# A change to a kernel

A Trainium2 kernel in Tile for eight cores. Each change is traced through the code before it is run; then its result is given, and at the end why.

## The inputs

From the reference program:

~~~python
D_MODEL = 1024
BATCH = 1
SEQ = 1024
DEPTH = 2
GRID_W = 64
RET_HEADS = 4
RET_DK = 128
RET_DV = 128
RET_CHUNK = 128
NA_HEADS = 8
NA_DH = 64
NA_KH = 8
NA_KW = 16
GQA_HEADS = 8
GQA_KV_HEADS = 2
GQA_DH = 64
Q_BLOCK = 128
ROPE_THETA = 10000.0
RMS_EPS = 1e-6
LN_EPS = 1e-5
RET_W = RET_HEADS * RET_DV
NA_W = NA_HEADS * NA_DH
GQA_W = GQA_HEADS * GQA_DH
GQA_KV_W = GQA_KV_HEADS * GQA_DH
IN_SEGMENTS = (
    ("ret_q", RET_HEADS * RET_DK, False),
    ("ret_k", RET_HEADS * RET_DK, False),
    ("ret_v", RET_W, True),
    ("ret_z", RET_W, False),
    ("na_q", NA_W, False),
    ("na_k", NA_W, False),
    ("na_v", NA_W, True),
    ("na_z", NA_W, False),
    ("gqa_q", GQA_W, False),
    ("gqa_k", GQA_KV_W, False),
    ("gqa_v", GQA_KV_W, True),
    ("gqa_z", GQA_W, False),
    ("gate_a", D_MODEL, False),
    ("gate_b", D_MODEL, False),
    ("gate_c", D_MODEL, False),
)
D_IN = sum(s for _, s, _ in IN_SEGMENTS)
~~~

The reference program's inputs, by name, type and shape, before any split over the cores:

~~~text
x: bfloat16 [1, 1024, 1024]
w_in: bfloat16 [2, 1024, 8448]
ret_theta_fwd: bfloat16 [2, 4]
ret_theta_bwd: bfloat16 [2, 4]
ret_gn_gain: bfloat16 [2, 512]
na_rpb: bfloat16 [2, 8, 15, 31]
gqa_q_norm: bfloat16 [2, 64]
gqa_k_norm: bfloat16 [2, 64]
w_branch_a: bfloat16 [2, 512, 1024]
w_branch_b: bfloat16 [2, 512, 1024]
w_branch_c: bfloat16 [2, 512, 1024]
w_out: bfloat16 [2, 1024, 1024]
ln_gain: bfloat16 [2, 1024]
ln_bias: bfloat16 [2, 1024]
~~~

## The kernel

This version passes the check below. Parts that the changes do not touch are left out, as marked.

~~~python
import contextlib
import math
import numpy as np
import concourse.bass as bass
from concourse import mybir
from concourse.libnrt import PhysicalAddress, get_dma_mask_from_physical, logical_to_physical_core_id
from concourse.masks import make_identity
from concourse.kernels.custom_comms.mesh import tile_mesh_allgather_device, tile_mesh_alltoall_device
BF = mybir.dt.bfloat16
F16 = mybir.dt.float16
F32 = mybir.dt.float32
I32 = mybir.dt.int32
ALU = mybir.AluOpType
ACTF = mybir.ActivationFunctionType
X = mybir.AxisListType.X
ET = mybir.EngineType
G8 = [list(range(8))]
ALL = ("core_a", "core_b", "hbm")
DEPTH = 2
L = 1024
D = 1024
ALPHA = (2.0 * DEPTH) ** 0.25
NEG = -1.0e30
SCR = 128.0 ** -0.5
SEG = {}
# ... lines 26 to 31 left out
NKB = [4, 4, 5, 5, 5, 5, 4, 4]
QI = [[i for i in range(8) if KB0[i] <= kb < KB0[i] + NKB[i]] for kb in range(8)]
POFF = [sum(len(QI[j]) for j in range(kb)) for kb in range(9)]
def input_shard_spec():
    return {
        "x": (None, ALL, None),
        "na_rpb": (None, ALL, None, None),
        "ret_theta_fwd": (None, ("core_a", "core_b")),
        "ret_theta_bwd": (None, ("core_a", "core_b")),
        "ret_gn_gain": (None, ("core_a", "core_b")),
    }
def _tables():
    t = np.arange(L, dtype=np.float32)
    inv = 1.0 / (10000.0 ** np.linspace(0.0, 1.0, 64, dtype=np.float32))
    ang = t[:, None] * inv[None, :]
    c, s = np.cos(ang), np.sin(ang)
    lay = lambda a: np.ascontiguousarray(a.reshape(-1, 128, a.shape[-1]).transpose(1, 0, 2)).astype(np.float32)
    half = np.zeros((2, 128, 1040), np.float32)
    for h in range(2):
        half[h, :, 0:256] = lay(c[512 * h:512 * h + 512]).reshape(128, 256)
        half[h, :, 256:512] = lay(s[512 * h:512 * h + 512]).reshape(128, 256)
        tl = np.arange(512, dtype=np.float32)
        dq = 512 - tl if h == 0 else tl + 1
        dk = 511 - tl if h == 0 else tl
        half[h, :, 528:1040] = dq[None, :]
        half[h, :, 512:516] = dk.reshape(4, 128).T
        half[h, :, 516] = h
        half[h, :, 517] = 1 - h
    n = 16
    iax = 10000.0 ** (-np.arange(n, dtype=np.float32) / n)
    row, col = np.floor(t / 64), t % 64
    a = np.concatenate([row[:, None] * iax, col[:, None] * iax], -1)
    ac, as_ = np.cos(a), np.sin(a)
    g = lay(np.concatenate([ac, ac, -as_, as_], -1))
    gk = np.zeros((8, 128, 2, 128), np.float32)
    for p in range(8):
        b = 4 * (p % 2) + 2 * ((p // 2) % 2)
        gk[p] = g[:, b:b + 2]
    q = np.arange(64)
    cs = np.clip(q - 8, 0, 48)
    k = np.arange(64)
    ok = (k[None] >= cs[:, None]) & (k[None] < cs[:, None] + 16)
    cm = np.where(ok, 0.0, NEG).astype(np.float32)
    flip = np.zeros((128, 128), np.float32)
    for p in range(128):
        flip[p, 64 * (p // 64) + 63 - p % 64] = 1.0
    cm = np.concatenate([np.concatenate([cm[::-1], cm[::-1]], 0), flip], 1)
    return half, g, gk, cm
def kernel(tc, ins, outs):
    nc = tc.nc
    pid = nc.partition_id()
    half_np, g_np, gk_np, cm_np = _tables()
    half_d = nc.inline_tensor(half_np, "t_half")
    g_d = nc.inline_tensor(g_np, "t_g")
    gk_d = nc.inline_tensor(gk_np, "t_gk")
    cm_d = nc.inline_tensor(cm_np, "t_cm")
    scr = nc.dram_tensor("rpb_scr", [15, DEPTH, 160], BF)
    w_in = ins["w_in"]
    rh = pid // 2
    kvh = pid // 4
    half = pid % 2
    mate = (pid // 2) * 2 + 1 - pid % 2
    qoff = ((pid // 2) % 2) * 2
    with contextlib.ExitStack() as es:
        P1 = es.enter_context(tc.sbuf_pool(name="const", bufs=1))
        PW = es.enter_context(tc.sbuf_pool(name="wts", bufs=1))
        PA = es.enter_context(tc.sbuf_pool(name="act", bufs=1))
        P2 = es.enter_context(tc.sbuf_pool(name="work", bufs=2))
        PSB = es.enter_context(tc.psum_pool(name="psb", bufs=4))
        PSM = es.enter_context(tc.psum_pool(name="psm", bufs=2))
        PSA = es.enter_context(tc.psum_pool(name="psa", bufs=2))
        def big():
            return PSB.tile([128, 512], F32, tag="big", name="big")
        def mm():
            return PSM.tile([128, 512], F32, tag="mm", name="mm")
        def warm(n, lhsT, rhs):
            ps = mm()
            for _ in range(n):
                nc.tensor.matmul(ps[:], lhsT=lhsT, rhs=rhs, start=True, stop=True)
        def acc(shape, dt=F32):
            return PSA.tile(shape, dt, tag="acc", name="acc")
        def load_w1(l, gate=None):
            wr = w_in[l].rearrange("(k p) c -> p k c", p=128)
            wn = PW.tile([128, 8, 128], BF, tag="wn", name="wn")
            wret = PW.tile([128, 8, 512], BF, tag="wret", name="wret")
            wkv = PW.tile([128, 8, 128], BF, tag="wkv", name="wkv")
            ws = PW.tile([128, 8, 256], BF, tag="ws", name="ws")
            def ld(dst, off, n, idx):
                nc.sync.dma_start(out=dst, in_=wr[:, :, bass.ds(idx * n + off, n)])
            def first():
                if l:
                    nc.scalar.copy(wn[0:1, 0, :].rearrange("p (j c) -> p j c", j=2)[:, :, 0:1], gate()[:, 0:2].unsqueeze(2))
                ld(wn[:, :, 0:64], SEG["nq"], 64, pid)
                ld(wn[:, :, 64:128], SEG["nk"], 64, pid)
            def second():
                if gate is not None:
                    nc.scalar.copy(wkv[0:1, 0, :].rearrange("p (j c) -> p j c", j=2)[:, :, 0:1], gate()[:, 0:2].unsqueeze(2))
                ld(wkv[:, :, 0:64], SEG["ck"], 64, kvh)
                ld(wkv[:, :, 64:128], SEG["cv"], 64, kvh)
            def fourth():
                if gate is not None:
                    nc.scalar.copy(wret[0:1, 0, :].rearrange("p (j c) -> p j c", j=4)[:, :, 0:1], gate().unsqueeze(2))
                for j, n in enumerate(("rq", "rk", "rv", "rz")):
                    ld(wret[:, :, 128 * j:128 * j + 128], SEG[n], 128, rh)
            def third():
                if gate is not None:
                    nc.scalar.copy(ws[0:1, 0, :].rearrange("p (j c) -> p j c", j=4)[:, :, 0:1], gate().unsqueeze(2))
                for j, n in enumerate(("cq", "nv", "nz", "cz")):
                    ld(ws[:, :, 64 * j:64 * j + 64], SEG[n], 64, pid)
            return (wn, wret, wkv, ws), (first, second, third, fourth)
        def load_w2(l, gate=None):
            wr = w_in[l].rearrange("(k p) c -> p k c", p=128)
            wg = PW.tile([128, 8, 3, 128], BF, tag="wg", name="wg")
            if gate is not None:
                nc.scalar.copy(wg[0:1, 0, :, 0:1], gate[0:1, 1, 7, 3, 0:3].unsqueeze(2))
            for j in range(3):
                nc.sync.dma_start(out=wg[:, :, j, :], in_=wr[:, :, bass.ds(pid * 128 + SEG["ga"] + 1024 * j, 128)])
            wxa = PW.tile([128, 4, 128], BF, tag="wxa", name="wxa")
            nc.sync.dma_start(out=wxa[:], in_=ins["w_branch_a"][l].rearrange("(h d) c -> d h c", d=128)[:, :, bass.ds(pid * 128, 128)])
            wx = [wxa]
            for n in ("w_branch_b", "w_branch_c"):
                t = PW.tile([128, 8, 128], BF, tag="wx" + n[-1], name="wx")
                for a in range(2 if gate is not None else 0):
                    nc.scalar.copy(t[64 * a:64 * a + 1, 0, 0:1], gate[64 * a:64 * a + 1, 1, 7, 3, 0:1])
                for a in range(2):
                    nc.sync.dma_start(out=t[64 * a:64 * a + 64], in_=ins[n][l].rearrange("(h d) c -> d h c", d=64)[:, :, bass.ds(pid * 128, 128)])
                wx.append(t)
            return wg, wx
        def load_wo(l, gate):
            wo = PA.tile([128, 8, 1024], BF, tag="wo", name="wo")
            nc.scalar.copy(wo[0:1].rearrange("p (q k) c -> p q k c", q=2)[:, :, 0, 0:1], gate)
            for q in range(2):
                nc.sync.dma_start(out=wo[:, 4 * q:4 * q + 4, :], in_=ins["w_out"][l][q * 512:q * 512 + 512, :].rearrange("(k p) c -> p k c", p=128))
            return wo
        def rsqrt(v, n, tag):
            y = P2.tile([128, n], F32, tag=tag + "y", name="y")
            t = P2.tile([128, n], F32, tag=tag + "t", name="t")
            nc.vector.tensor_scalar(out=y[:].bitcast(I32), in0=v.bitcast(I32), scalar1=-0.5, scalar2=1597463007.0, op0=ALU.mult, op1=ALU.add)
            for _ in range(2):
                nc.vector.tensor_tensor(out=t[:], in0=y[:], in1=y[:], op=ALU.mult)
                nc.vector.scalar_tensor_tensor(out=t[:], in0=t[:], scalar=-0.5, in1=v, op0=ALU.mult, op1=ALU.mult)
                nc.vector.scalar_tensor_tensor(out=y[:], in0=t[:], scalar=1.5, in1=y[:], op0=ALU.add, op1=ALU.mult)
            return y
        def prsqrt(v, n, tag, eps, scale=None):
            y = P2.tile([128, n], F32, tag=tag + "y", name="y")
            nc.vector.tensor_scalar(out=y[:], in0=v, scalar1=1.0 if scale is None else scale, scalar2=eps, op0=ALU.mult, op1=ALU.add)
            nc.gpsimd.tensor_tensor(out=y[:], in0=y[:], in1=mhalf[:, 0:n], op=ALU.pow)
            return y
        def bc(ap, shape):
            return ap.to_broadcast(shape)
        def gather_x(src, gb):
            xo = PA.tile([128, 2, 4, 128], BF, tag="xo", name="xo")
            for h in range(2):
                pt = acc([128, 4, 128], BF)
                for k in range(4):
                    nc.tensor.transpose(pt[:, k, :], src[:, (4 * h + k) * 128:(4 * h + k + 1) * 128], ident[:])
                if gb is None:
                    if h == 0:
                        nc.vector.tensor_copy(xo[:, h], pt[:])
                    else:
                        nc.scalar.copy(xo[:, h], pt[:])
                else:
                    for k in range(4):
                        g, b = gb[0][:, 4 * h + k:4 * h + k + 1], gb[1][:, 4 * h + k:4 * h + k + 1]
                        if h == 0:
                            nc.vector.tensor_scalar(out=xo[:, h, k, :], in0=pt[:, k, :], scalar1=g, scalar2=b, op0=ALU.mult, op1=ALU.add)
                        else:
                            nc.scalar.activation(xo[:, h, k, :], pt[:, k, :], ACTF.Identity, bias=b, scale=g)
            xa = PA.tile([128, 2, 8, 4, 128], BF, tag="xa", name="xa")
            xav = [xa[:, h].rearrange("p r k c -> p r (k c)") for h in range(2)]
            with tc.collective(replica_groups=G8, shared_outs=xav, sems=2) as cc:
                incs = []
                for h in range(2):
                    incs.append(cc.remote_dma_broadcast_einops(xav[h], xo[:, h].rearrange("p k c -> p (k c)"), remote_sem=cc.sems[h], repeat="R p f -> S p R f"))
                for h in range(2):
                    cc.wait_inc(cc.sems[h], incs[h], acquire=[xav[h]])
            return xa, xo
        def load_gq():
            gq = PA.tile([128, 8, 128], F32, name="gq", tag="gq")
            nc.sync.dma_start(out=gq[:], in_=g_d[:])
            return gq
        def load_ln(l):
            t = P1.tile([128, 2, D], BF, name="lgb", tag="lgb")
            nc.sync.dma_start(out=t[:, 0, :], in_=ins["ln_gain"][l].partition_broadcast(128))
            nc.sync.dma_start(out=t[:, 1, :], in_=ins["ln_bias"][l].partition_broadcast(128))
            return t
        def na_tables(l):
            tm = tts[l]
            nc.gpsimd.tensor_tensor(out=tm[:], in0=tts[l][:], in1=bc(cmt[:, 0:64].unsqueeze(1), [128, 16, 64]), op=ALU.add)
            bi = P2.tile([128, 10, 64], BF, name="bi", tag="bi")
            nc.vector.tensor_copy(bi[:], tm[:, 3:13, :])
            nc.vector.memset(bi[64:128, 0, :], NEG)
            nc.vector.memset(bi[0:64, 8, :], NEG)
            nc.vector.memset(bi[:, 9, :], NEG)
            return tm, bi
        def gqa_tables(l):
            g32 = P1.tile([128, 2, 2, 64], F32, name="g32", tag="g32")
            nc.vector.tensor_scalar(out=g32[:, 0, 0, :], in0=qkg[:, l, 0, :], scalar1=0.125, scalar2=None, op0=ALU.mult)
            nc.vector.tensor_copy(g32[:, 1, 0, :], qkg[:, l, 1, :])
            nc.vector.tensor_copy(g32[:, :, 1, 0:32], g32[:, :, 0, 32:64])
            nc.vector.tensor_copy(g32[:, :, 1, 32:64], g32[:, :, 0, 0:32])
            gk = P2.tile([128, 2, 128], F32, name="gk", tag="gk", bufs=1)
            nc.gpsimd.tensor_tensor(out=gk[:], in0=gkt[:], in1=bc(g32[:, 1].rearrange("p t c -> p (t c)").unsqueeze(1), [128, 2, 128]), op=ALU.mult)
            return g32, gk
        def gq_table(l, g32):
            gq = gqs[0] if l == 0 else load_gq()
            nc.gpsimd.tensor_tensor(out=gq[:], in0=gq[:], in1=bc(g32[:, 0].rearrange("p t c -> p (t c)").unsqueeze(1), [128, 8, 128]), op=ALU.mult)
            return gq
        with tc.manual_schedule(engines={ET.DVE, ET.Pool, ET.Activation, ET.SP, ET.PE}):
            xrow = PA.tile([128, D], BF, name="xrow", tag="xnb")
            nc.sync.dma_start(out=xrow[:], in_=ins["x"][0])
            ident = P1.tile([128, 128], BF, name="ident")
            make_identity(nc, ident[:])
            mhalf = P1.tile([128, 4], F32, name="mhalf")
            nc.vector.memset(mhalf[:], -0.5)
            pad = P1.tile([15, DEPTH, 160], BF, name="pad")
            nc.vector.memset(pad[:], 0.0)
            nc.sync.dma_start(out=pad[:, :, 48:79], in_=ins["na_rpb"][:, 0].rearrange("l r c -> r l c"))
            th = P1.tile([128, 2, DEPTH], BF, name="th")
            for j, n in enumerate(("ret_theta_fwd", "ret_theta_bwd")):
                nc.sync.dma_start(out=th[:, j, :], in_=ins[n].rearrange("l o -> (o l)").partition_broadcast(128))
            W1, parts = load_w1(0, lambda: xo0[0:1, 1, 3, 124:128])
            parts[0]()
            hs = P1.tile([128, 16], F32, name="hs")
            nc.sync.dma_start(out=hs[:], in_=half_d[bass.ds(half, 1)].rearrange("o p c -> (o p) c")[:, 512:528])
            tts = [P1.tile([128, 16, 64], BF, name="tt", tag=f"tt{l}") for l in range(DEPTH)]
            for t in tts:
                nc.gpsimd.memset(t[:], 0.0)
            stg = PA.tile([128, 3, 896], F32, tag="pTn", name="stg")
            dif = stg[:, 2, :]
            nc.gpsimd.iota(dif, pattern=[[1, 896]], base=-384, channel_multiplier=-1, allow_small_or_imprecise_dtypes=True)
            vt = PA.tile([128, 2, 8, 66], BF, name="vt")
            nc.gpsimd.memset(vt[:, :, :, 64:66], 2.0)
            qTn = PA.tile([128, L], BF, name="qTn")
            kTn = PA.tile([128, L], BF, name="kTn")
            qTg = PA.tile([128, L], BF, name="qTg")
            kTg = PA.tile([128, L], BF, name="kTg")
            for t in (qTn, kTn, qTg, kTg):
                nc.vector.memset(t[64:128, :], 0.0)
            xa, xo0 = gather_x(xrow, None)
            dq = PA.tile([128, 512], F32, tag="yb", name="dq")
            nc.sync.dma_start(out=dq[:], in_=half_d[bass.ds(half, 1)].rearrange("o p c -> (o p) c")[:, 528:1040])
            cmt = P1.tile([128, 192], F32, name="cmt")
            nc.sync.dma_start(out=cmt[:], in_=cm_d[:])
            nc.sync.dma_start(out=scr[:], in_=pad[:])
            def load_tt(l):
                for a in range(2):
                    s_ = bass.AP(scr, 160 * l, [[1, 64], [160 * DEPTH, 15], [1, 64]])
                    nc.sync.dma_start(out=tts[l][64 * a:64 * a + 64, a:a + 15, :], in_=s_)
            parts[1]()
            parts[2]()
            load_tt(0)
            qkg = P1.tile([128, DEPTH, 2, 64], BF, name="qkg")
            for j, n in enumerate(("gqa_q_norm", "gqa_k_norm")):
                nc.sync.dma_start(out=qkg[:, :, j, :], in_=ins[n][:, :].flatten().partition_broadcast(128).rearrange("p (l c) -> p l c", l=DEPTH))
            gkt = P1.tile([128, 2, 128], F32, name="gkt")
            nc.sync.dma_start(out=gkt[:], in_=gk_d[bass.ds(pid, 1)].rearrange("o p r c -> (o p) r c"))
            parts[3]()
            htab = P1.tile([128, 512], F32, name="htab")
            nc.sync.dma_start(out=htab[:], in_=half_d[bass.ds(half, 1)].rearrange("o p c -> (o p) c")[:, 0:512])
            gnb = P1.tile([128, DEPTH, 128], BF, name="gnb")
            nc.sync.dma_start(out=gnb[:], in_=ins["ret_gn_gain"][:, :].flatten().partition_broadcast(128).rearrange("p (l c) -> p l c", l=DEPTH))
            gqs = [load_gq()]
            W2 = load_w2(0)
            load_tt(1)
            lgT = P1.tile([128, 2, 8], BF, name="lgT")
            nc.sync.dma_start(out=lgT[:, 0], in_=ins["ln_gain"][0].rearrange("(k p) -> p k", p=128), allow_slow_non_contiguous=True)
            nc.sync.dma_start(out=lgT[:, 1], in_=ins["ln_bias"][0].rearrange("(k p) -> p k", p=128), allow_slow_non_contiguous=True)
            lgb0 = load_ln(0)
            th32 = P1.tile([128, 2, DEPTH], F32, name="th32")
            nc.vector.tensor_copy(th32[:], th[:])
            tabs = P1.tile([128, 2, DEPTH], F32, name="tabs")
            nc.vector.tensor_scalar(out=tabs[:], in0=th32[:], scalar1=-1.0, scalar2=None, op0=ALU.mult)
            nc.vector.tensor_tensor(out=tabs[:], in0=tabs[:], in1=th32[:], op=ALU.min)
            nc.scalar.activation(tabs[:], tabs[:], ACTF.Exp)
            nc.scalar.activation(tabs[:], tabs[:], ACTF.Ln, bias=1.0)
            lw = P1.tile([128, 2, DEPTH], F32, name="lw")
            nc.vector.tensor_scalar(out=lw[:], in0=th32[:], scalar1=0.0, scalar2=None, op0=ALU.min)
            nc.vector.tensor_tensor(out=lw[:], in0=lw[:], in1=tabs[:], op=ALU.subtract)
            lwn = P1.tile([128, 2, DEPTH], F32, name="lwn")
            nc.vector.tensor_scalar(out=lwn[:], in0=lw[:], scalar1=-1.0, scalar2=None, op0=ALU.mult)
            def strip_table(l):
                st = P2.tile([128, 896], BF, name="strip", tag="strip")
                e = stg
                nc.vector.tensor_scalar(out=e[:, 0], in0=dif, scalar1=0.0, scalar2=lw[:, 0, l:l + 1], op0=ALU.max, op1=ALU.mult)
                nc.vector.tensor_scalar(out=e[:, 1], in0=dif, scalar1=0.0, scalar2=lwn[:, 1, l:l + 1], op0=ALU.min, op1=ALU.mult)
                nc.vector.scalar_tensor_tensor(out=e[:, 0], in0=e[:, 0], scalar=math.log(SCR), in1=e[:, 1], op0=ALU.add, op1=ALU.add)
                nc.scalar.activation(st[:], e[:, 0], ACTF.Exp)
                return st
            hc = hs[:, 4:5]
            nh = hs[:, 5:6]
            lk = P1.tile([128, DEPTH], F32, name="lk")
            lq = P1.tile([128, DEPTH], F32, name="lq")
            nc.vector.tensor_scalar(out=lk[:], in0=lw[:, 1], scalar1=hc, scalar2=None, op0=ALU.mult)
            nc.vector.scalar_tensor_tensor(out=lk[:], in0=lw[:, 0], scalar=nh, in1=lk[:], op0=ALU.mult, op1=ALU.add)
            nc.vector.tensor_scalar(out=lq[:], in0=lw[:, 0], scalar1=hc, scalar2=None, op0=ALU.mult)
            nc.vector.scalar_tensor_tensor(out=lq[:], in0=lw[:, 1], scalar=nh, in1=lq[:], op0=ALU.mult, op1=ALU.add)
            wkt = []
            for l in range(DEPTH):
                wk = P2.tile([128, 4], F32, name="wk", tag="wk")
                nc.scalar.activation(wk[:], hs[:, 0:4], ACTF.Exp, scale=lk[:, l:l + 1])
                wkt.append(wk)
            strips = [strip_table(0)]
            def own_slices():
                xav = xa[:].rearrange("p h r k c -> p h r (k c)")
                xq = PA.tile([128, 2, 2, 512], BF, tag="sT", name="xq")
                xh = PA.tile([128, 2, 4, 512], BF, tag="xh", name="xh")
                for q in range(2):
                    nc.vector.tensor_copy(xq[:, q], xav[:, q, bass.ds(half * 4 + qoff, 2), :])
                    nc.vector.tensor_copy(xh[:, q], xav[:, q, bass.ds(half * 4, 4), :])
                return xq, xh
            def wq_table(l):
                wq = P2.tile([128, 512], BF, name="wq", tag="wq")
                e = stg
                nc.vector.tensor_scalar(out=e[:, l, 0:512], in0=dq[:], scalar1=lq[:, l:l + 1], scalar2=math.log(SCR), op0=ALU.mult, op1=ALU.add)
                nc.scalar.activation(wq[:], e[:, l, 0:512], ACTF.Exp)
                return wq
            xqh = own_slices()
            wqs = [wq_table(l) for l in range(DEPTH)]
            strips.append(strip_table(1))
            for t in (kTn, kTg):
                nc.vector.memset(t[64:65, :], 1.0)
            flip = P1.tile([128, 128], BF, name="flip")
            nc.vector.tensor_copy(flip[:], cmt[:, 64:192])
            tables0 = gqa_tables(0), na_tables(0)
        cosr = htab[:, 0:256].rearrange("p (r c) -> p r c", r=4)
        sinr = htab[:, 256:512].rearrange("p (r c) -> p r c", r=4)
        def qk_norm_rope(dst, rawv, table, n):
            sq = P2.tile([128, n, 64], F32, tag=("rt2" if n == 8 else "sq2"), name="sq")
            nc.scalar.activation(sq[:], rawv, ACTF.Square)
            ss = P2.tile([128, n], F32, tag=f"ss{n}", name="ss")
            nc.vector.tensor_reduce(out=ss[:], in_=sq[:], axis=X, op=ALU.add)
            if n == 8:
                nc.vector.tensor_scalar(out=ss[:], in0=ss[:], scalar1=1.0 / 64.0, scalar2=1e-6, op0=ALU.mult, op1=ALU.add)
            t2 = P2.tile([128, n, 64], F32, tag=("rt2" if n == 8 else "sq2"), name="t2")
            nc.vector.tensor_tensor(out=t2[:, :, 0:32], in0=rawv[:, :, 32:64], in1=table[:, :, 64:96], op=ALU.mult)
            nc.vector.tensor_tensor(out=t2[:, :, 32:64], in0=rawv[:, :, 0:32], in1=table[:, :, 96:128], op=ALU.mult)
            t1 = P2.tile([128, n, 64], F32, tag=("rt1" if n == 8 else "t12"), name="t1")
            nc.vector.tensor_tensor(out=t1[:], in0=rawv, in1=table[:, :, 0:64], op=ALU.mult)
            nc.vector.tensor_tensor(out=t1[:], in0=t1[:], in1=t2[:], op=ALU.add)
            rs_ = rsqrt(ss[:], n, f"rg{n}") if n == 8 else prsqrt(ss[:], n, f"rg{n}", 1e-6, 1.0 / 64.0)
            nc.vector.tensor_tensor(out=dst, in0=t1[:], in1=bc(rs_[:].unsqueeze(2), [128, n, 64]), op=ALU.mult)
        def send_o(src_rows, n, tag):
            pt = acc([128, n, 128], BF)
            for j in range(n):
                nc.tensor.transpose(pt[:, j, :], src_rows[:, 128 * j:128 * j + 128], ident[:])
            oT = P2.tile([128, n, 128], BF, tag="oT" + tag, name="oT", bufs=1)
            nc.scalar.copy(oT[:], pt[:])
            og = PA.tile([128, 8, n * 128], BF, tag={"a": "oga", "b": "sraw", "c0": "kva", "c1": "gq"}[tag], name="og")
            tile_mesh_allgather_device(tc, og[:], oT[:].rearrange("p j c -> p (j c)"), "R p f -> S p R f", replica_groups=G8)
            return og
        for l in range(DEPTH):
            wn, wret, wkv, ws = W1
            wg, wx = W2
            def xl(r, k):
                return xa[:, k // 4, r, k % 4, :]
            def xr(h, k):
                return xa[:, k // 4, 4 * h:4 * h + 4, k % 4, :]
            g32, GK = gqa_tables(l) if l else tables0[0]
            xq, xh = xqh if l == 0 else own_slices()
            pns = [mm(), mm()]
            for q in range(2):
                for hh in range(2):
                    for k in range(4 * q, 4 * q + 4):
                        nc.tensor.matmul(pns[hh][:], lhsT=wn[:, k, :], rhs=xr(hh, k), start=(k == 0), stop=(k == 7))
            pk = acc([128, 2, 128])
            for r in range(2):
                for k in range(8):
                    nc.tensor.matmul(pk[:, r, :], lhsT=xq[:, k // 4, r, 128 * (k % 4):128 * (k % 4) + 128], rhs=wkv[:, k, :], start=(k == 0), stop=(k == 7))
            if l:
                nc.vector.memset(qTn[64:65, :], 0.0)
                nc.vector.memset(qTg[64:65, :], 0.0)
            kvx = PA.tile([128, 384], BF, tag="kvx", name="kvx")
            kraw = P2.tile([128, 2, 64], F32, tag="kraw", name="kraw", bufs=1)
            nc.scalar.copy(kraw[:], pk[:, :, 0:64])
            nc.scalar.copy(kvx[:, 256:384].rearrange("p (r c) -> p r c", r=2), pk[:, :, 64:128])
            for hh in range(2):
                nc.scalar.mul(qTn[0:64, hh * 512:hh * 512 + 512], pns[hh][0:64, :], 0.125)
                nc.scalar.copy(kTn[0:64, hh * 512:hh * 512 + 512], pns[hh][64:128, :])
            qk_norm_rope(kvx[:, 128:256].rearrange("p (r c) -> p r c", r=2), kraw[:], GK, 2)
            sraw = PA.tile([128, 8, 256], F32, tag="sraw", name="sraw")
            sz = PA.tile([128, 8, 128], BF, tag="sz", name="sz")
            def row_blocks():
                for r2 in range(4):
                    pa = mm()
                    pav = pa[:].rearrange("p (r c) -> p r c", r=2)
                    for j in range(2):
                        for k in range(8):
                            nc.tensor.matmul(pav[:, j, :], lhsT=xl(2 * r2 + j, k), rhs=ws[:, k, :], start=(k == 0), stop=(k == 7))
                    nc.scalar.copy(sraw[:, 2 * r2:2 * r2 + 2, :], pav)
                nc.vector.tensor_copy(vt[:, 0, :, 0:64], sraw[:, :, 64:128])
                for h in range(2):
                    hs = slice(4 * h, 4 * h + 4)
                    tz = P2.tile([128, 4, 128], F32, tag="rt1", name="tz")
                    nc.scalar.activation(tz[:], sraw[:, hs, 128:256], ACTF.Tanh, scale=0.5)
                    nc.vector.scalar_tensor_tensor(out=sz[:, hs, :], in0=tz[:], scalar=1.0, in1=sraw[:, hs, 128:256], op0=ALU.add, op1=ALU.mult)
            if l == 0:
                row_blocks()
            strip, wk = strips[l], wkt[l]
            gnh = P2.tile([128, 128], F32, name="gnh", tag="gnh")
            nc.vector.tensor_scalar(out=gnh[:], in0=gnb[:, l, :], scalar1=0.5, scalar2=None, op0=ALU.mult)
            raw = PA.tile([128, 4, 512], F32, tag="raw", name="raw")
            rqk = PA.tile([128, 4, 2, 128], BF, tag="rqk", name="rqk")
            vr = PA.tile([128, 4, 128], BF, tag="vr", name="vr")
            kw = PA.tile([128, 4, 128], BF, tag="kw", name="kw")
            for r in range(4):
                pb = mm()
                for k in range(8):
                    nc.tensor.matmul(pb[:], lhsT=xh[:, k // 4, r, 128 * (k % 4):128 * (k % 4) + 128], rhs=wret[:, k, :], start=(k == 0), stop=(k == 7))
                nc.scalar.copy(raw[:, r, :], pb[:])
            for h in range(2):
                rr = slice(2 * h, 2 * h + 2)
                s4 = raw[:, rr, 0:256].rearrange("p r (s t c) -> p r s t c", s=2, t=2)
                t1 = P2.tile([128, 2, 2, 2, 64], F32, tag="rt1", name="rt1")
                t2 = P2.tile([128, 2, 2, 2, 64], F32, tag="rt2", name="rt2")
                for r in range(2):
                    cb = bc(cosr[:, 2 * h + r].unsqueeze(1), [128, 4, 64])
                    sb_ = bc(sinr[:, 2 * h + r].unsqueeze(1), [128, 2, 64])
                    nc.vector.tensor_tensor(out=t1[:, r].rearrange("p s t c -> p (s t) c"), in0=s4[:, r].rearrange("p s t c -> p (s t) c"), in1=cb, op=ALU.mult)
                    nc.vector.tensor_tensor(out=t2[:, r, :, 0, :], in0=s4[:, r, :, 1, :], in1=sb_, op=ALU.mult)
                    nc.vector.tensor_tensor(out=t2[:, r, :, 1, :], in0=s4[:, r, :, 0, :], in1=sb_, op=ALU.mult)
                d4 = rqk[:, rr].rearrange("p r s (t c) -> p (r s) t c", t=2)
                t1v = t1[:].rearrange("p r s t c -> p (r s) t c")
                t2v = t2[:].rearrange("p r s t c -> p (r s) t c")
                nc.vector.tensor_tensor(out=d4[:, :, 0, :], in0=t1v[:, :, 0, :], in1=t2v[:, :, 0, :], op=ALU.subtract)
                nc.vector.tensor_tensor(out=d4[:, :, 1, :], in0=t1v[:, :, 1, :], in1=t2v[:, :, 1, :], op=ALU.add)
            nc.scalar.copy(vr[:], raw[:, :, 256:384])
            szr = PA.tile([128, 4, 128], F32, tag="szr", name="szr")
            zg = P2.tile([128, 4, 128], F32, tag="on", name="zg", bufs=1)
            nc.scalar.activation(szr[:], raw[:, :, 384:512], ACTF.Tanh, scale=0.5)
            nc.gpsimd.tensor_tensor(out=zg[:], in0=raw[:, :, 384:512], in1=bc(gnh[:].unsqueeze(1), [128, 4, 128]), op=ALU.mult)
            nc.vector.scalar_tensor_tensor(out=szr[:], in0=szr[:], scalar=1.0, in1=zg[:], op0=ALU.add, op1=ALU.mult)
            nc.vector.tensor_tensor(out=kw[:], in0=rqk[:, :, 1, :], in1=bc(wk[:].unsqueeze(2), [128, 4, 128]), op=ALU.mult)
            pS = acc([128, 128])
            for r in range(4):
                nc.tensor.matmul(pS[:], lhsT=kw[:, r, :], rhs=vr[:, r, :], start=(r == 0), stop=(r == 3))
            nc.scalar.copy(kvx[:, 0:128], pS[:])
            kva = PA.tile([128, 8, 384], BF, tag="kva", name="kva")
            tile_mesh_allgather_device(tc, kva[:], kvx[:], "R p f -> S p R f", replica_groups=G8)
            TM, BI = na_tables(l) if l else tables0[1]
            if l == 0:
                ax = PA.tile([128, D], F32, tag="ax", name="ax")
                nc.gpsimd.tensor_scalar(out=ax[:], in0=xrow[:], scalar1=ALPHA, scalar2=None, op0=ALU.mult)
            GQ = gq_table(l, g32)
            nm = P2.tile([128, 8], BF, tag="nm", name="nm")
            nm2 = P2.tile([128, 4], BF, tag="nm2", name="nm2")
            bif = BI[:].rearrange("p m c -> p (m c)")
            for i in range(8):
                ps = big()
                k0 = KB0[i] * 128
                bt = bif if 2 <= i <= 5 else TM[:, 2 * (KB0[i] - i) + 7:2 * (KB0[i] - i) + 15, :].rearrange("p m c -> p (m c)")
                nc.tensor.matmul(ps[:], lhsT=qTn[:, i * 128:i * 128 + 128], rhs=kTn[:, k0:k0 + 512], start=True, stop=False)
                nc.tensor.matmul(ps[:], lhsT=flip[:], rhs=bt[:, 0:512], start=False, stop=True)
                nc.vector.tensor_reduce(out=nm[:, i:i + 1], in_=ps[:], axis=X, op=ALU.max, negate=True)
            ps = big()
            for i in range(2, 6):
                k0 = KB0[i] * 128 + 512
                po = ps[:, (i - 2) * 64:(i - 2) * 64 + 64]
# ... lines 490 to 493 left out
            kTr = PA.tile([128, 4, 128], BF, tag="kTr", name="kTr")
            qTr = PA.tile([128, 4, 128], BF, tag="qTr", name="qTr")
            qTw = PA.tile([128, 512], BF, tag="qTw", name="qTw")
# ... lines 497 to 505 left out
            sT = PA.tile([128, 4, 512], BF, tag="sT", name="sT")
# ... lines 507 to 511 left out
            S_o = PA.tile([128, 1, 128], BF, tag="S_o", name="S_o")
            nc.vector.tensor_copy(S_o[:], kva[:, bass.ds(mate, 1), 0:128])
            wo = load_wo(l, kva[0:1, 0:2, 0:1])
            po = acc([128, 4, 128])
            for i in range(4):
                for kb in range(4):
                    nc.tensor.matmul(po[:, i, :], lhsT=sT[:, kb, i * 128:i * 128 + 128], rhs=vr[:, kb, :], start=(kb == 0), stop=False)
                nc.tensor.matmul(po[:, i, :], lhsT=qTw[:, i * 128:i * 128 + 128], rhs=S_o[:, 0, :], start=False, stop=True)
            st6 = P2.tile([128, 4, 6], F32, tag="st6", name="st6")
            mv = P2.tile([128, 4, 2], F32, tag="mv", name="mv")
            for i in range(4):
                nc.vector.bn_stats(st6[:, i, :], po[:, i, :])
                nc.vector.bn_aggr(mv[:, i, :], st6[:, i, :])
            rr_ = prsqrt(mv[:, :, 1], 4, "rr", 1e-5)
            on = P2.tile([128, 4, 128], F32, tag="on", name="on", bufs=1)
            for i in range(4):
                nc.vector.tensor_scalar(out=on[:, i, :], in0=po[:, i, :], scalar1=mv[:, i, 0:1], scalar2=rr_[:, i:i + 1], op0=ALU.subtract, op1=ALU.mult)
            sa = PA.tile([128, 4, 128], BF, tag="sa", name="sa")
            nc.vector.tensor_tensor(out=sa[:], in0=on[:], in1=szr[:], op=ALU.mult)
            Oa = send_o(sa[:].rearrange("p r c -> p (r c)"), 4, "a")
            gqr = PA.tile([128, 8, 64], BF, tag="gqr", name="gqr")
            qk_norm_rope(gqr[:], sraw[:, :, 0:64], GQ, 8)
            pt = acc([64, 8, 128], BF)
            for r in range(8):
                nc.tensor.transpose(pt[:, r, :], gqr[:, r, :], ident[:])
            nc.scalar.copy(qTg[0:64, :].rearrange("p (r c) -> p r c", r=8), pt[:])
            kg = PA.tile([128, 4, 128], BF, tag="kg", name="kg")
            nc.vector.tensor_copy(kg[:], kva[:, bass.ds(kvh * 4, 4), 128:256])
            nc.vector.tensor_copy(vt[:, 1, :, 0:64].rearrange("p (s r) c -> p s r c", r=2), kva[:, bass.ds(kvh * 4, 4), 256:384].rearrange("p s (r c) -> p s r c", r=2))
            pt = acc([64, 8, 128], BF)
            for r in range(8):
                nc.tensor.transpose(pt[:, r, :], kg[:, r // 2, 64 * (r % 2):64 * (r % 2) + 64], ident[:])
            nc.scalar.copy(kTg[0:64, :].rearrange("p (r c) -> p r c", r=8), pt[:])
            for hh in range(2):
                pr = acc([128, 512])
                for j in range(4):
# ... lines 548 to 550 left out
            ng2 = P2.tile([128, 8, 2], BF, tag="ng2", name="ng2")
            ng = P2.tile([128, 8], BF, tag="ng", name="ng")
            pTn = PA.tile([128, 36, 128], BF, tag="pTn", name="pTn")
            FL = [(kb, i) for kb in range(8) for i in QI[kb]]
            def gqa_max(i, c):
                ps = big()
                nc.tensor.matmul(ps[:], lhsT=qTg[:, i * 128:i * 128 + 128], rhs=kTg[:, c * 512:c * 512 + 512], start=True, stop=True)
                nc.vector.tensor_reduce(out=ng2[:, i, c:c + 1], in_=ps[:], axis=X, op=ALU.max, negate=True)
            def na_exp(t):
                ps = big()
                blocks = FL[4 * t:4 * t + 4]
                for kb in sorted({b[0] for b in blocks}):
# ... lines 563 to 565 left out
                    for j in js:
                        i = blocks[j][1]
                        d = kb - i
                        bt = BI[:, 2 * (d + 2):2 * (d + 2) + 2, :] if 2 <= i <= 5 else TM[:, 2 * d + 7:2 * d + 9, :]
                        nc.tensor.matmul(ps[:, j * 128:j * 128 + 128], lhsT=bt.rearrange("p m c -> p (m c)"), rhs=flip[:], start=False, stop=(j == js[-1]))
                nc.scalar.activation(pTn[:, 4 * t:4 * t + 4, :], ps[:].rearrange("p (j c) -> p j c", c=128), ACTF.Exp)
# ... lines 572 to 576 left out
            sb = PA.tile([128, 8, 64], BF, tag="sb", name="sb")
            for hh in range(2):
# ... lines 579 to 583 left out
                rd = P2.tile([128, 4], F32, tag="rd", name="rd")
# ... lines 585 to 589 left out
            scb = PA.tile([128, 8, 64], BF, tag="scb", name="scb")
            Oc = []
            pTs, pos = [None, None], [None, None]
            def put_max(hh):
                pr = acc([128, 512])
                for j in range(4):
                    nc.tensor.matmul(pr[:, j * 128:j * 128 + 128], lhsT=bc(ng[:, 4 * hh + j:4 * hh + j + 1], [128, 128]), rhs=ident[:], start=True, stop=True)
                nc.scalar.copy(qTg[64:65, hh * 512:hh * 512 + 512], pr[64:65, :])
                pTs[hh] = PA.tile([128, 8, 512], BF, tag=("xh", "raw")[hh], name="pT")
            def gqa_exp(hh, kb):
                ps = big()
                nc.tensor.matmul(ps[:], lhsT=kTg[:, kb * 128:kb * 128 + 128], rhs=qTg[:, hh * 512:hh * 512 + 512], start=True, stop=True)
                nc.scalar.activation(pTs[hh][:, kb, :], ps[:], ACTF.Exp)
            def gqa_pv(hh, kb):
                if kb == 0:
                    pos[hh] = acc([128, 4, 66])
                for j in range(4):
                    nc.tensor.matmul(pos[hh][:, j, 0:65], lhsT=pTs[hh][:, kb, j * 128:j * 128 + 128], rhs=vt[:, 1, kb, 0:65], start=(kb == 0 and j == 0), stop=(kb == 7 and j == 3))
            def gqa_send(hh):
                po = pos[hh]
                rd = P2.tile([128, 4], F32, tag="rd", name="rd")
                nc.vector.reciprocal(rd[:], po[:, :, 64])
                for j in range(4):
                    i = hh * 4 + j
                    nc.vector.scalar_tensor_tensor(out=scb[:, i, :], in0=po[:, j, 0:64], scalar=rd[:, j:j + 1], in1=sz[:, i, 64:128], op0=ALU.mult, op1=ALU.mult)
                Oc.append(send_o(scb[:, 4 * hh:4 * hh + 4, :].rearrange("p r c -> p (r c)"), 2, f"c{hh}"))
            put_max(0)
            for kb in range(8):
# ... lines 618 to 629 left out
            tg = PA.tile([128, 3, 8, 128], F16, tag="tg", name="tg")
            for b in range(3):
                for hh in range(2):
# ... lines 633 to 635 left out
                    nc.scalar.activation(tg[:, b, 4 * hh:4 * hh + 4, :], pg[:].rearrange("p (r c) -> p r c", r=4), ACTF.Tanh, scale=0.5)
            if l + 1 < DEPTH:
                W1, parts = load_w1(l + 1, lambda: kva[0:1, 0, 0:4])
                for f in (0, 1, 3, 2):
                    parts[f]()
            lgb = lgb0 if l == 0 else load_ln(l)
            ysum = PA.tile([128, 8, 128], F32, tag="sT", name="ysum")
            yb = PA.tile([128, 8, 128], F32, tag="yb", name="yb")
# ... lines 644 to 654 left out
            for a in range(2):
                par = lambda t: t.rearrange("p (j a) c -> p a j c", a=2)[:, a]
                nc.vector.scalar_tensor_tensor(out=par(yb[:]), in0=par(tg[:, 1]), scalar=1.0, in1=py[a][:].rearrange("p (j c) -> p j c", j=4), op0=ALU.add, op1=ALU.mult)
            nc.vector.tensor_tensor(out=ysum[:], in0=ysum[:], in1=yb[:], op=ALU.add)
            py = [big(), big()]
            yc = PA.tile([128, 8, 128], F32, tag="yb", name="yc")
            ys = PA.tile([128, 8, 128], BF, tag="ys", name="ys")
            for hh in range(2):
# ... lines 663 to 665 left out
                if hh == 0:
                    warm(4, scb[:, 4:6, :].rearrange("p r c -> p (r c)"), wo[:, 0, 0:512])
                else:
                    warm(8, Oc[1][:, 7, 0:128], wo[:, 0, 0:512])
                hs = slice(4 * hh, 4 * hh + 4)
# ... lines 671 to 675 left out
            yr = PA.tile([128, 8, 128], BF, tag="yr", name="yr")
            tile_mesh_alltoall_device(tc, yr[:], ys[:], replica_groups=G8)
            hT = PA.tile([128, D], F32, tag="yb", name="hT")
            s6 = P2.tile([128, 4, 6], F32, tag="s6", name="s6")
            for nh_ in range(4):
                cs = slice(nh_ * 256, nh_ * 256 + 256)
                po = mm() if nh_ < 2 else big()
                for m in range(8):
                    nc.tensor.matmul(po[:, 0:256], lhsT=yr[:, m, :], rhs=wo[:, m, cs], start=(m == 0), stop=(m == 7))
                nc.vector.scalar_tensor_tensor(out=hT[:, cs], in0=po[:, 0:256], scalar=0.5, in1=ax[:, cs], op0=ALU.mult, op1=ALU.add)
                nc.vector.bn_stats(s6[:, nh_, :], hT[:, cs])
            mv = P2.tile([128, 2], F32, tag="mvl", name="mvl")
            nc.vector.bn_aggr(mv[:], s6[:].rearrange("p a b -> p (a b)"))
            rl = prsqrt(mv[:, 1:2], 1, "rl", 1e-5)
            if l + 1 < DEPTH:
                xnb = PA.tile([128, D], BF, tag="xnb", name="xnb")
                nc.vector.tensor_scalar(out=xnb[:], in0=hT[:], scalar1=mv[:, 0:1], scalar2=rl[:], op0=ALU.subtract, op1=ALU.mult)
                lgT32 = P1.tile([128, 2, 8], F32, name="lgT32")
# ... lines 694 to 699 left out
                ax = PA.tile([128, D], F32, tag="ax", name="ax")
                nc.gpsimd.tensor_scalar(out=ax[:], in0=hT[:], scalar1=ALPHA, scalar2=None, op0=ALU.mult)
            else:
                ob = PA.tile([128, 4, 256], BF, tag="xnb", name="ob")
# ... lines 704 to 708 left out
                with tc.collective(replica_groups=G8, shared_outs=fin, sems=4) as cc:
                    for arm in tc.SwitchCoreId([ET.Pool]):
# ... lines 711 to 716 left out
                        if rank:
                            for h in range(4):
                                cc.remote_dma(fin[h][:, rank, :], ob[:, h, :], remote_sem=cc.sems[h], pid=to.pnc, routing_id=to.rid, dma_engine_mask=mask)
                        else:
                            cc.wait_entry_barrier(synchronizes=fin)
                            for h in range(4):
                                cc.wait_inc(cc.sems[h], 14, acquire=[fin[h]])
                nc.sync.dma_start(out=outs[0][0, 0:128, :], in_=ob[:].rearrange("p h c -> p (h c)"))
                with tc.If(pid == 0):
                    for h in range(4):
                        nc.sync.dma_start(out=outs[0][0, 128:1024, 256 * h:256 * h + 256].rearrange("(r p) f -> p r f", p=128), in_=fin[h][:, 1:8, :])
~~~

## The check

Each version is built for the chip and then run in the instruction-level simulator with its race detector on. The run must end, and the outputs must be finite and agree with the reference within bounds. A version can fail by a data race, a semaphore race, a deadlock, NaN or inf, wrong values, a read of memory that it has not written, or a refusal by the build. The simulator fills memory that was never written with NaN and refuses most reads of bytes that still belong to an earlier tile. Tile gives a tile its slot at its first write; tiles of one tag take their slots in the order in which the code first writes them, while other ready work may be reordered; a deadlock over slots is found when the kernel is built.

## Change 1, to the kernel above

~~~diff
--- before.py
+++ after.py
@@ -225,12 +225,12 @@
             nc.vector.memset(bi[:, 9, :], NEG)
             return tm, bi
         def gqa_tables(l):
-            g32 = P1.tile([128, 2, 2, 64], F32, name="g32", tag="g32")
+            g32 = P1.tile([128, 2, 2, 64], F32, name="g32", tag=f"g32{l}")
             nc.vector.tensor_scalar(out=g32[:, 0, 0, :], in0=qkg[:, l, 0, :], scalar1=0.125, scalar2=None, op0=ALU.mult)
             nc.vector.tensor_copy(g32[:, 1, 0, :], qkg[:, l, 1, :])
             nc.vector.tensor_copy(g32[:, :, 1, 0:32], g32[:, :, 0, 32:64])
             nc.vector.tensor_copy(g32[:, :, 1, 32:64], g32[:, :, 0, 0:32])
-            gk = P2.tile([128, 2, 128], F32, name="gk", tag="gk", bufs=1)
+            gk = P2.tile([128, 2, 128], F32, name="gk", tag="gk")
             nc.gpsimd.tensor_tensor(out=gk[:], in0=gkt[:], in1=bc(g32[:, 1].rearrange("p t c -> p (t c)").unsqueeze(1), [128, 2, 128]), op=ALU.mult)
             return g32, gk
         def gq_table(l, g32):
@@ -286,12 +286,12 @@
                 nc.sync.dma_start(out=qkg[:, :, j, :], in_=ins[n][:, :].flatten().partition_broadcast(128).rearrange("p (l c) -> p l c", l=DEPTH))
             gkt = P1.tile([128, 2, 128], F32, name="gkt")
             nc.sync.dma_start(out=gkt[:], in_=gk_d[bass.ds(pid, 1)].rearrange("o p r c -> (o p) r c"))
-            parts[3]()
-            htab = P1.tile([128, 512], F32, name="htab")
-            nc.sync.dma_start(out=htab[:], in_=half_d[bass.ds(half, 1)].rearrange("o p c -> (o p) c")[:, 0:512])
             gnb = P1.tile([128, DEPTH, 128], BF, name="gnb")
             nc.sync.dma_start(out=gnb[:], in_=ins["ret_gn_gain"][:, :].flatten().partition_broadcast(128).rearrange("p (l c) -> p l c", l=DEPTH))
             gqs = [load_gq()]
+            htab = P1.tile([128, 512], F32, name="htab")
+            nc.sync.dma_start(out=htab[:], in_=half_d[bass.ds(half, 1)].rearrange("o p c -> (o p) c")[:, 0:512])
+            parts[3]()
             W2 = load_w2(0)
             load_tt(1)
             lgT = P1.tile([128, 2, 8], BF, name="lgT")
@@ -353,7 +353,15 @@
                 nc.vector.memset(t[64:65, :], 1.0)
             flip = P1.tile([128, 128], BF, name="flip")
             nc.vector.tensor_copy(flip[:], cmt[:, 64:192])
-            tables0 = gqa_tables(0), na_tables(0)
+            gnhs = []
+            for l in range(DEPTH):
+                gnh = P2.tile([128, 128], F32, name="gnh", tag="gnh")
+                nc.vector.tensor_scalar(out=gnh[:], in0=gnb[:, l, :], scalar1=0.5, scalar2=None, op0=ALU.mult)
+                gnhs.append(gnh)
+            gts = [gqa_tables(0)]
+            tables0 = na_tables(0)
+            gq0 = gq_table(0, gts[0][0])
+            gts.append(gqa_tables(1))
         cosr = htab[:, 0:256].rearrange("p (r c) -> p r c", r=4)
         sinr = htab[:, 256:512].rearrange("p (r c) -> p r c", r=4)
         def qk_norm_rope(dst, rawv, table, n):
@@ -387,7 +395,7 @@
                 return xa[:, k // 4, r, k % 4, :]
             def xr(h, k):
                 return xa[:, k // 4, 4 * h:4 * h + 4, k % 4, :]
-            g32, GK = gqa_tables(l) if l else tables0[0]
+            g32, GK = gts[l]
             xq, xh = xqh if l == 0 else own_slices()
             pns = [mm(), mm()]
             for q in range(2):
@@ -425,11 +433,12 @@
                     tz = P2.tile([128, 4, 128], F32, tag="rt1", name="tz")
                     nc.scalar.activation(tz[:], sraw[:, hs, 128:256], ACTF.Tanh, scale=0.5)
                     nc.vector.scalar_tensor_tensor(out=sz[:, hs, :], in0=tz[:], scalar=1.0, in1=sraw[:, hs, 128:256], op0=ALU.add, op1=ALU.mult)
+            gqr = PA.tile([128, 8, 64], BF, tag="gqr", name="gqr")
             if l == 0:
                 row_blocks()
+                qk_norm_rope(gqr[:], sraw[:, :, 0:64], gq0, 8)
             strip, wk = strips[l], wkt[l]
-            gnh = P2.tile([128, 128], F32, name="gnh", tag="gnh")
-            nc.vector.tensor_scalar(out=gnh[:], in0=gnb[:, l, :], scalar1=0.5, scalar2=None, op0=ALU.mult)
+            gnh = gnhs[l]
             raw = PA.tile([128, 4, 512], F32, tag="raw", name="raw")
             rqk = PA.tile([128, 4, 2, 128], BF, tag="rqk", name="rqk")
             vr = PA.tile([128, 4, 128], BF, tag="vr", name="vr")
@@ -468,11 +477,10 @@
             nc.scalar.copy(kvx[:, 0:128], pS[:])
             kva = PA.tile([128, 8, 384], BF, tag="kva", name="kva")
             tile_mesh_allgather_device(tc, kva[:], kvx[:], "R p f -> S p R f", replica_groups=G8)
-            TM, BI = na_tables(l) if l else tables0[1]
+            TM, BI = na_tables(l) if l else tables0
             if l == 0:
                 ax = PA.tile([128, D], F32, tag="ax", name="ax")
                 nc.gpsimd.tensor_scalar(out=ax[:], in0=xrow[:], scalar1=ALPHA, scalar2=None, op0=ALU.mult)
-            GQ = gq_table(l, g32)
             nm = P2.tile([128, 8], BF, tag="nm", name="nm")
             nm2 = P2.tile([128, 4], BF, tag="nm2", name="nm2")
             bif = BI[:].rearrange("p m c -> p (m c)")
@@ -529,8 +537,8 @@
             sa = PA.tile([128, 4, 128], BF, tag="sa", name="sa")
             nc.vector.tensor_tensor(out=sa[:], in0=on[:], in1=szr[:], op=ALU.mult)
             Oa = send_o(sa[:].rearrange("p r c -> p (r c)"), 4, "a")
-            gqr = PA.tile([128, 8, 64], BF, tag="gqr", name="gqr")
-            qk_norm_rope(gqr[:], sraw[:, :, 0:64], GQ, 8)
+            if l:
+                qk_norm_rope(gqr[:], sraw[:, :, 0:64], gq_table(l, g32), 8)
             pt = acc([64, 8, 128], BF)
             for r in range(8):
                 nc.tensor.transpose(pt[:, r, :], gqr[:, r, :], ident[:])
~~~

### Trace

1. The hunks, in order.
 - `gqa_tables`: tag `g32` becomes `g320`/`g321` in P1 (bufs=1). `gk` loses `bufs=1`, so it takes P2's bufs=2.
 - SP loads: `gqs`, `htab` and `parts[3]()` (`wret`) change order.
 - Prologue: both `gnh` tiles, `gqa_tables(0)`, `na_tables(0)`, `gq_table(0, ...)` and `gqa_tables(1)` now run here.
 - Loop head: `g32, GK = gts[l]`.
 - Layer 0 calls `qk_norm_rope` right after `row_blocks()`. `gqr` is declared before it.
 - `gnh = gnhs[l]`; `TM, BI` come from `tables0`; the `GQ` line goes.
 - Later, the norm runs only under `if l:`, with `gq_table(l, g32)` inside the call.

2. Names and scope. `tables0` is now the pair from `na_tables(0)`, and `TM, BI = na_tables(l) if l else tables0` unpacks two values. `gts[l]` is a pair `(g32, gk)`. `GQ` is not used in any printed line after the change. The new `for l in range(DEPTH)` leaves `l` at 1, but the main loop sets it again before any printed closure reads it.

3. Reordered loads. Does `parts[3]()` move past something that needs it? `parts` is `(first, second, third, fourth)`, so index 3 writes `wret`. Its first reader is the matmul `rhs=wret[:, k, :]` in layer 0, long after. Its gate copy reads `xo0[0:1, 1, 3, 124:128]`, written earlier by `gather_x` (partly left out, though the `nc.scalar` writes of `xo[:, h]` for h=1 are printed). The SP DMA into `wret` follows that copy as a write-after-write on the same tile. `load_gq()` needs only the empty slot of tag `gq`. No cycle.

4. `gnh`. It reads `gnb`, loaded by the SP DMA above. Tag `gnh` in P2 has two slots: l=0 takes slot 0 and l=1 takes slot 1, with no third tile. Layer 0 reads `gnhs[0]` in the `zg` multiply, layer 1 reads `gnhs[1]`. Values are the same as before.

5. Two live sets of tables. `gqa_tables(0)` writes `g320` and `gk` slot 0. `gqa_tables(1)` writes `g321` and `gk` slot 1 from `qkg[:, 1]`, which the two `qkg` DMAs fill for all DEPTH. With the old single slots, the second `gk` would wait for layer 0's `GK` reader, which is traced later. The two slots remove that wait. `gq_table(0, gts[0][0])` reads `g320`, still intact.

6. Tag `gq`, one slot. First writes in code order: the layer 0 load, layer 0's `og` for `c1`, layer 1's `load_gq()`, layer 1's `og` for `c1`. Moving `gq_table(1)` later within layer 1 keeps that order. The layer 0 table's reads end before the `c1` gather. Does layer 1's load need something later? It waits for the readers of layer 0's `Oc[1]`, which end in layer 0 projection. No cycle.

7. `gqr` and `sraw`. Layer 0: `row_blocks()` copies all eight r blocks to `sraw` (r2 = 0 writes 0:2, r2 = 3 writes 6:8), then the norm reads `sraw[:, :, 0:64]`, shape [128, 8, 64], into `gqr`. Its tag has one slot; layer 0's transposes read it before layer 1's norm writes it. Layer 1 declares `gqr` early, but takes the slot only at that later write. The layer 1 call of `row_blocks` is in left-out lines; the norm remains at its former place there. Rotations of `rt1`: tz, tz, t1, then the two rotation tiles, each finished before its slot returns. `rt2` goes sq, t2, then rotation t2 twice; sq is read by the reduce before that. Each of these tags still has two slots.

8. Engine rules. The gq multiply is Pool on SBUF F32 with a broadcast along dim 1, as its operands were before. Rawv is SBUF. No new PSUM operand appears.

9. Space. Growth is g32 +1024 bytes and gk +1024, so 2048 bytes per partition. `gnh` already had two slots. The kernel leans on shared tags and `bufs=1`, so is the total near the limit? Added up by pool, unpadded.
 - P1: ident 256, mhalf 16, pad 640, th 8, hs 64, tt 4096, cmt 768, qkg 512, gkt 1024, htab 2048, gnb 512, lgT 32, lgb 4096, th32/tabs/lw/lwn 64, lk/lq 16, flip 256, g32 2048, lgT32 64: 16520.
 - PW: 2048 + 8192 + 2048 + 4096 + 6144 + 1024 + 2048 + 2048 = 27648.
 - PA: xnb 2048, xo 2048, xa 16384, pTn 10752 (the `stg` size), vt 2112, four qT/kT 8192, yb 4096, sT 4096, xh 8192, raw 8192, kvx 768, sraw 8192, sz 2048, rqk 2048, vr 1024, kw 1024, szr 2048, kva 6144, gq 4096, oga 8192, ax 4096, kTr/qTr/qTw 3072, S_o 256, wo 16384, sa/gqr/kg/sb/scb 5120, tg 6144, ys and yr 4096: 140864.

10. P2, with two slots unless marked: bi 2560, gk 2048, strip 3584, wq 2048, rt2 4096, sq2 1024, rt1 4096, t12 1024, the four oT 3072 (one slot each, taking b as width 4 because its `og` uses the 8192-byte `sraw` tag), kraw 512, gnh 1024, on 2048: 27136. Small tiles (wk, ss, rg, nm, nm2, st6, mv, rr, ng2, ng, rd, s6, mvl, rl) come to 936. P2 is 28072.

11. Total after the change: 16520 + 27648 + 140864 + 28072 = 213104 bytes. The Trainium skill's SBUF page gives 224 KiB active per partition, less 16 KiB of DMA-descriptor scratch, about 208 KiB usable: 212992 bytes. The sum is 112 bytes over. Before the change it was 211056, which fits with about 1,800 to spare: 213104 − 2048 = 211056, and the spare is smaller than the growth of 2048. Rounding each small tile up to 32 bytes gives 213664 after and 211616 before: the former fits and the latter state does not, by 672 bytes. Left-out lines (`fin` among them) can only add tiles or reuse tags.

12. Weighing. Ordering, slots and values hold in steps 2 to 8, the riskiest being the second `gk`, closed by its second slot. The space sum exceeds the usable amount on both countings, while the earlier version fits on both. It is met at the build, before any run. The margin is thin, and the skill's figure is approximate, so a pass stays possible. The forecast is that the build refuses the kernel for lack of SBUF.

Verdict before the run: the build refuses it (chance of passing: 36 in 100).

### Result

The version was refused by the build.

~~~text
ValueError: Not enough space for pool "work" with 27.8125 kb per partition, max_allocated=0 in MemoryType.SB. There was 27 kb per partition left
Pool allocated at kernel.py:111
~~~

## Trying a fix

Steps 9 to 11 found it. The 27.8125 kb wanted by pool "work" is P2 at 28480 bytes with small tiles padded, against 27 kb (27648) left: 832 bytes short. The second `gk` slot and second `g32` tile add 1024 each. At least 832 bytes must come back; `gkt`, dead after layer 1's multiply, can hold that product.

~~~diff
--- before.py
+++ after.py
@@ -231,5 +231,5 @@
             nc.vector.tensor_copy(g32[:, :, 1, 0:32], g32[:, :, 0, 32:64])
             nc.vector.tensor_copy(g32[:, :, 1, 32:64], g32[:, :, 0, 0:32])
-            gk = P2.tile([128, 2, 128], F32, name="gk", tag="gk")
+            gk = gkt if l else P2.tile([128, 2, 128], F32, name="gk", tag="gk", bufs=1)
             nc.gpsimd.tensor_tensor(out=gk[:], in0=gkt[:], in1=bc(g32[:, 1].rearrange("p t c -> p (t c)").unsqueeze(1), [128, 2, 128]), op=ALU.mult)
             return g32, gk
~~~

P2 drops by 1024 bytes to 26.8125 kb, under the 27 kb left by 192 bytes, and P1 does not grow. Layer 0's `gk` is the only tile of its tag, so no slot wait arises. `gqa_tables(1)` overwrites `gkt` on Pool after `gqa_tables(0)` has read it, elementwise in place as `gq_table` does. The remaining risk is a later fault that the build refusal hid. Chance of passing: 86 in 100.

The patched version passed the check.

The run confirms that 1024 bytes less in "work" is enough; it was not run on a chip. The patch cures the fault: both layers' tables are still built in the prologue, and only the second `gk` slot and the unscaled `gkt` are given up. Layer 0's `g32` is last read in `gq_table(0, ...)`, before `gqa_tables(1)`, so tag `g32` could likely hold both layers; no run tested that.

## Why change 1 failed

The rule, from the message, is that a pool's whole request must fit in what the pools placed earlier leave. `g32` takes its growth from "const", which lowers the space left; `gk` adds its growth to the request itself. Before the change "work" would ask 26.8125 KiB of 28 KiB, and those 1216 spare bytes protected the kernel. The growth of 2048 exceeds them.

On a chip. The build refuses this version, so no program exists and nothing reaches a chip.

The trace in hindsight. The forecast was right, by the true cause: steps 9 to 11 summed the space. Step 11 is false in "the former fits and the latter state does not, by 672 bytes". With 32-byte rounding, 213664 is 672 bytes over 212992, and 211616 fits with about 1,200 to spare; step 12 uses the right order. Step 3 is also false in calling `gather_x` "partly left out": it is printed whole, and its finding there stands.

The message settles the doubt over rounding. Step 10's large tiles, 27136 bytes, plus its small ones rounded to 32 bytes, 1344 for both slots, give exactly the request. So 28072 was 408 short, and its guess of width 4 for `b` agrees. Step 7 leaned on an unprinted layer 1 call. The trace's three earlier pools, rounded the same way, sum to 185184 bytes and would leave 27808 of 212992; the printed lines do not show what takes the other 160 bytes. Step 10 marks only the `oT` tiles as having one slot; `kraw` and `on` have `bufs=1` too, and its bytes for them already count one slot each. The patched version passed, so the check finds no second fault in what the patch left of the change.

To carry over. When a change adds a tag or a slot, or makes a tile larger, in a kernel whose SBUF is nearly full, add up every pool in bytes with small tiles rounded to 32 bytes, and compare the growth with the space the last pool had to spare.
